# A change to a kernel

A Trainium2 kernel in raw Bass. Each change is traced through the code before it is run; then its result is given, and at the end why.

## The inputs

From the reference program:

~~~python
D_MODEL = 1024
BATCH = 1
SEQ = 128
DEPTH = 2
DEC_BATCH = 1
DEC_SEQ = 512
PAST_LEN = 128
GRID_W = 64
HEAD_DIM = 64
NA_HEADS = 8
NA_WIDTH = NA_HEADS * HEAD_DIM
FNET_GROUPS = 4
FNET_GROUP_DIM = 128
FNET_WIDTH = FNET_GROUPS * FNET_GROUP_DIM
WIN_ROWS = 8
WIN_COLS = 16
D_FF = 2816
N_SUB = 3
N_MOD = 3 * N_SUB
IN_WIDTH = 3 * NA_WIDTH + FNET_WIDTH + 2 * D_MODEL
Q_BLOCK = 128
ATTN_SCALE = HEAD_DIM ** -0.5
ALPHA = (2 * DEPTH) ** 0.25
BETA = (8 * DEPTH) ** -0.25
LN_EPS = 1e-5
NEG_INF = -1e30
kernel_name = 'hybrid_fnet_natten_macaron_deepnorm_step'
_drawn_inputs = setup_inputs
def setup_inputs(seed: int = 0) -> dict:
    key = jax.random.key(seed)
    ks = jax.random.split(key, 20)
    nrm = lambda k_, shape, s: jax.random.normal(k_, shape, jnp.float32) * s
    return {
        'x_prompt': nrm(ks[0], (BATCH, SEQ, D_MODEL), 1.0),
        'x_sample': nrm(ks[1], (DEC_BATCH, DEC_SEQ, D_MODEL), 1.0),
        'cache_k': nrm(ks[2], (DEC_BATCH, DEPTH, NA_HEADS, PAST_LEN, HEAD_DIM), 1.0),
        'cache_v': nrm(ks[3], (DEC_BATCH, DEPTH, NA_HEADS, PAST_LEN, HEAD_DIM), 1.0),
        'c': nrm(ks[4], (DEC_BATCH, D_MODEL), 1.0),
        'c_ctx': nrm(ks[5], (D_MODEL,), 1.0),
        'w_ada': nrm(ks[6], (DEPTH, D_MODEL, N_MOD * D_MODEL), 0.5 * D_MODEL ** -0.5),
        'b_ada': nrm(ks[7], (DEPTH, N_MOD * D_MODEL), 0.01),
        'ln_g': 1.0 + nrm(ks[8], (DEPTH, N_SUB, D_MODEL), 0.01),
        'ln_b': nrm(ks[9], (DEPTH, N_SUB, D_MODEL), 0.01),
        'w_ff1_up': nrm(ks[10], (DEPTH, D_MODEL, 2 * D_FF), D_MODEL ** -0.5),
        'w_ff1_down': nrm(ks[11], (DEPTH, D_FF, D_MODEL), BETA * D_FF ** -0.5),
        'w_in': nrm(ks[12], (DEPTH, D_MODEL, IN_WIDTH), D_MODEL ** -0.5),
        'rpb': nrm(ks[13], (DEPTH, NA_HEADS, 2 * WIN_ROWS - 1, 2 * WIN_COLS - 1), 0.02),
        'w_fourier': nrm(ks[14], (DEPTH, FNET_WIDTH, D_MODEL), BETA * FNET_WIDTH ** -0.5),
        'w_na_out': nrm(ks[15], (DEPTH, NA_WIDTH, D_MODEL), BETA * NA_WIDTH ** -0.5),
        'w_out': nrm(ks[16], (DEPTH, D_MODEL, D_MODEL), BETA * D_MODEL ** -0.5),
        'w_ff2_up': nrm(ks[17], (DEPTH, D_MODEL, 2 * D_FF), D_MODEL ** -0.5),
        'w_ff2_down': nrm(ks[18], (DEPTH, D_FF, D_MODEL), BETA * D_FF ** -0.5),
    }
def setup_inputs(seed=0):
    import zlib
    import numpy as np
    out = dict(_drawn_inputs(seed))
    spreads = {}
    factors = {'cache_k': 8.0, 'cache_v': 8.0, 'b_ada': 4.264, 'rpb': 8.0, 'w_na_out': 3.68}
    for name, (base, spread) in spreads.items():
        noise = np.random.default_rng([zlib.crc32(name.encode()), seed]).standard_normal(out[name].shape)
        drawn = base * np.exp(spread * noise) if base else spread * noise
        out[name] = __import__('jax').numpy.asarray(drawn.astype(out[name].dtype))
    for name, factor in factors.items():
        out[name] = (out[name] * factor).astype(out[name].dtype)
    return out
~~~

## The kernel

This version passes the check below. Parts that the changes do not touch are left out, as marked.

~~~python
import numpy as np
from contextlib import ExitStack
import concourse.bass as bass
import concourse.mybir as mybir
F32 = mybir.dt.float32
F32R = mybir.dt.float32r
BF16 = mybir.dt.bfloat16
ALU = mybir.AluOpType
ACT = mybir.ActivationFunctionType
AX_X = mybir.AxisListType.X
P = 128
D = 1024
KD = D // P
DEPTH = 2
LAT, CTX = 512, 128
T = LAT + CTX
HT = T // 2
FF = 2816
HEADS, HD = 8, 64
NA = HEADS * HD
GRID_W, ROWS = 64, LAT // 64
WIN = 16
# ... lines 23 to 28 left out
QTILE = 16
QB = GRID_W // QTILE
WCOLS = 32
# ... lines 32 to 34 left out
BIAS_OFF = (16, 8, 0)
TW = 48
# ... lines 37 to 40 left out
ADA_SUB = 3 * KD
TILES = 92
USES = 199
PIECES = 11
OPERANDS = (("part", 0), ("sum", 0), ("sum", 1), ("part", 1), ("sum", 2), ("sum", 3), ("part", 3))
SEVEN = 16
DOWN_PAIRS = (4, 2)
LATE_PAIRS = 1
BIAS_STEPS = {1: (0,), 2: (1,), 3: (2,), 4: (3,), 6: (4, 5)}
# ... lines 50 to 55 left out
class Count:
    def __init__(self, sem, per_layer, first=0):
        self.sem, self.per_layer, self.first = sem, per_layer, first
        self.base, self.n = first, 0
    def at(self, back=0):
        return self.base + (self.n - back)
    def next(self, k=1):
        self.n += k
        return self.at()
# ... lines 65 to 75 left out
def check_counts(counts):
    for c in counts:
        assert c.at() == c.first + DEPTH * c.per_layer, (c.sem, c.at(), c.first, c.per_layer)
def build(nc, a):
    ctx = ExitStack()
    with ctx:
        def sb(name, shape, dt=F32):
            return ctx.enter_context(nc.sbuf_tensor(name, shape, dt))
        def sem(name):
            return ctx.enter_context(nc.semaphore(name))
# ... lines 86 to 105 left out
        mods = [sb(f"mods{s}", [P, 2, ADA_SUB]) for s in range(3)]
# ... lines 107 to 112 left out
        def at(name, off, shape, dt=F32):
            size = 4 * int(np.prod(shape[1:]))
            assert off + size <= zone_bytes, (name, off + size)
            return nc.alloc_sbuf_tensor_at(name, shape, dt, offset=z0 + off)
# ... lines 117 to 120 left out
        std = at("std", 33280, [P, 2, HT])
        u32 = at("u32", 35840, [P, 8, HT])
# ... lines 123 to 127 left out
        sq = at("sq", 40960, [P, 4, HT])
# ... lines 129 to 155 left out
        def operand_source(r, j):
            kind, q = OPERANDS[j]
# ... lines 158 to 166 left out
        def kept_block(w, j):
            hi, lo = w
# ... lines 169 to 178 left out
        scol = at("scol", 49248, [P, KD, 2])
        first_w = [at(f"first_w{i}", off, [P, D])[:, :] for i, off in enumerate(
            (21504, 25600, 29696, 40960, 45056, *range(51200, 92160, 4096)))]
        first_w.append(ada_w[:, 1, :])
        first_row = [w.rearrange("p (k n) -> p k n", k=KD) for w in first_w[0:2 * ON_PE]]
# ... lines 184 to 190 stand in the diff
        pr = at("pr", 30848, [P, 4, 384])
        PT = at("PT", 36992, [P, 4, 384])
        PWl = at("PWl", 43136, [P, 2, LAT], F32R)
        CXh = at("CXh", 47232, [P, 2, 256], F32R)
        CXl = at("CXl", 49280, [P, 2, 256], F32R)
        odd = at("odd", 19456, [P, 2, HALFW])
        bm = at("bm", 51328, [P, 4, 384])
        Fh = at("Fh", 57472, [P, 5, 256], F32R)
        Fl = at("Fl", 62592, [P, 5, 256], F32R)
        OT = at("OT", 67712, [P, 4, T])
        y32 = at("y32", 77952, [P, 4, T])
        PWh = at("PWh", 88192, [P, 2, LAT], F32R)
# ... lines 203 to 210 left out
        def bank(u, b, lo, hi, p0=0, p1=P):
# ... lines 212 to 222 left out
        def heads_out(n):
            return psum[:, 4 + n % 2, 0:P]
        def piece_out(f, w):
            return psum[:, 6 + f % 2, 0:w]
        UNIT = [(h, QB) for h in range(4)] + [(2 * p + e, j) for p in range(2) for j in range(QB) for e in range(2)]
        STEPS = len(UNIT) // 2
# ... lines 229 to 241 left out
        s_gath = sem("bias_gathered")
# ... lines 243 to 263 left out
        s_dve = sem("vector_step")
# ... lines 265 to 277 left out
        s_xn = sem("normed")
        s_y = sem("post_norm_done")
        s_att = sem("attention_inputs")
        s_max = sem("max_ready")
        s_sc = sem("scores_ready")
# ... lines 283 to 288 stand in the diff
        s_pt = sem("probs_transposed")
        s_ptc = sem("probs_copied")
        s_mix = sem("branch_inputs_split")
        s_mrg = sem("merged_split")
        s_kv = sem("kv_stored")
# ... lines 294 to 311 left out
            nc.vector.sem_inc(s_stands["dve"], 1)
        s_stands = {e: sem("wait_taken_" + e) for e in ("pe", "act", "dve")}
        block = ctx.enter_context(nc.Block())
        def make(which, **other):
            per = dict(PER_LAYER)
# ... lines 317 to 323 stand in the diff
            first = dict(use=4, tile=1, ada=1, u=2 * KD, u32=2 * KD, mrg=4, add=1) | other
            return {k: Count(sems[k], per[k], first.get(k, 0)) for k in which}
        @block.sync
        def _(sp):
            def chunks_of(k):
                for j in range(2):
                    if k < ON_PE:
                        sp.dma_start(first_row[2 * k + j], a["ada_first"][j * ON_PE + k]).then_inc(s_ada0[k], 16)
                    else:
                        sp.dma_start(first_w[2 * k + j], a["ada"][j * KD + k]).then_inc(s_ada0[k], 16)
            def x_block(k):
                sp.dma_start(X[:, k, :], a["xT"][k]).then_inc(s_x[k], 16)
            def condition(v):
                sp.dma_start(csilu[:, v, :], a["c" if v == 0 else "c_ctx"].partition_broadcast(P)).then_inc(s_craw[v], 16)
            def first_tile(s):
                sp.dma_start(w_raw[:, s, :, :], a["wstream"][s]).then_inc(s_wload[s], 16)
# ... lines 340 to 354 left out
            sp.dma_start(ident[:, :], a["eye"]).then_inc(s_cst, 16)
            sp.dma_start(lng[:, :], a["lng"]).then_inc(s_cst, 16)
            sp.dma_start(lnb[:, :], a["lnb"]).then_inc(s_cst, 16)
            sp.dma_start(cst[:, :, :], a["dft_small"]).then_inc(s_cst, 16)
            for t in range(2, 20):
                sp.wait_ge(s_wsplit, t - 1)
# ... lines 361 to 369 stand in the diff
                    sp.dma_start(w_raw[:, s, :, :], a["wstream"][j * 2 + s]).then_inc(s_wload[s], 16)
            for h in range(2):
                for k in range(KD):
                    cols = slice(LAST_CUT * h, T if h else LAST_CUT)
                    sp.wait_ge(s_y, DEPTH * PER_LAYER["y"] - 2 * KD + (h * KD + k + 1))
                    sp.dma_start(a["yT"][k][:, cols], X[:, k, cols]).then_inc(s_out, 16)
            sp.wait_ge(s_out, 16 * 2 * KD)
        @block.tensor
        def _(pe):
            C = make("tile use full h u mean sum sqsum var att sc max scl pt ptc o of fill fev mix mrg opsplit prod snap tlow".split(), u=0)
            tile, use = C["tile"], C["use"]
            slot = [0]
# ... lines 382 to 435 left out
            def mean_of(u):
                pe.wait_ge(s_sum, C["sum"].next())
# ... lines 438 to 440 left out
            def variance_of(u):
                pe.wait_ge(s_sqsum, C["sqsum"].next())
# ... lines 443 to 475 left out
            def last_mean(u, h):
                pe.wait_ge(s_sum, C["sum"].next())
# ... lines 478 to 485 left out
            def last_variance(u, h):
                out = bank(u, 1, 0, last_width(h))
                if h == 0:
                    pe.wait_ge(s_sqsum, C["sqsum"].next())
                    mm = pe.matmul(out, ones[:, :], last_sqtotal[:, last_cols(h)], start=True, stop=True)
                else:
# ... lines 492 to 495 left out
                    for i in range(2):
                        pe.wait_ge(s_sq, DEPTH * PER_LAYER["sq"] - 1 + i)
# ... lines 498 to 542 left out
                over(pe, trips, [(tile, tiles_per), (use, uses_per), (C["full"], uses_per)]
                     + list(extra), body, pe_met)
# ... lines 545 to 577 left out
            def first_up():
# ... lines 579 to 582 left out
                late = [take(spare_f)]
# ... lines 584 to 591 left out
            def opening():
# ... lines 593 to 623 left out
                late = take(spare_f)
                one(late, 0, 2)
                one(late, 1)
                late = take(spare_h)
# ... lines 628 to 630 left out
            def seven_products(i):
# ... lines 632 to 636 left out
                for _ in range(2):
# ... lines 638 to 642 left out
                    for j, (out, mv, start, copied) in enumerate(order):
# ... lines 644 to 650 left out
                        hi, lo = operand(w_hi, j, slot[0]), operand(w_lo, j, slot[0])
# ... lines 652 to 691 left out
                        over(pe, size // 2, [(tile, 2), (use, 4), (C["prod"], 14), (C["opsplit"], 12), (C["snap"], 8)],
                             seven_products, pe_met)
# ... lines 694 to 704 left out
            def attention(hh):
# ... lines 706 to 820 left out
            def fourier_pieces():
# ... lines 822 to 834 left out
                def wave_piece(f, g, stored):
                    if g == 0:
                        held["w"] = [w.rearrange("p (k c) n -> p k (c n)", k=4) for w in vf_tiles.block(16)]
                        pe.wait_ge(s_fev, stored + 5)
# ... lines 839 to 859 left out
                def context_tokens(f, stored):
                    pe.wait_ge(s_fev, stored + f)
# ... lines 862 to 878 left out
            def mixing(first):
# ... lines 880 to 910 left out
                def gates(i):
                    tiles = Tiles()
                    for pair in range(2):
# ... lines 914 to 928 left out
                        if pair == 0:
                            pe.wait_ge(s_mix, C["mix"].at())
# ... lines 931 to 944 left out
                merged = C["mrg"].at()
                C["mrg"].next(2 * KD)
                def merged_ready(h, k):
                    pe.wait_ge(s_mrg, merged + (2 * k + 1 if h == 0 else 2 * KD))
                down_halves(KD, Mh, Ml, merged_ready, spare_o)
            pe.sem_inc(s_wstart, 1)
            for l in range(DEPTH):
                ffn(l > 0)
                mixing(l == 0)
                ffn(True, l == DEPTH - 1)
            assert slot[0] == 0
# ... lines 956 to 962 stand in the diff
                r = raw_slot[0]
                raw_slot[0] ^= 1
                if r == 0:
                    C["wraw"].next(16)
                act.wait_ge(s_wload[r], C["wraw"].at())
                C["whi"].next()
                act.wait_ge(s_wstart, C["whi"].at(back))
                if spare is None:
                    hi = w_hi[:, w_slot[0], :, :]
                    w_slot[0] ^= 1
                else:
                    hi = spare[0][:, :, :]
                act.activation(hi, w_raw[:, r, :, :], ACT.Copy).then_inc(s_whi, 1)
            op_raw = [0]
            def round_operand(j):
                if j == 0:
# ... lines 979 to 983 left out
                    act.wait_ge(s_wload[r], C["wraw"].at())
                    C["whi"].next()
                if OPERANDS[j][0] == "sum":
                    act.wait_ge(s_wsum, C["wsum"].next())
                act.activation(two_rows(operand(w_hi, j, w_slot[0])), operand_source(op_raw[0], j), ACT.Copy)\
                    .then_inc(s_ophi if j < 6 else s_whi, 1)
            def first_operands():
                act.wait_ge(s_wstart, C["whi"].at(-1))
                for j in range(4):
                    round_operand(j)
            def other_operands():
                act.wait_ge(s_wstart, C["whi"].at(-1))
                for j in range(4, 7):
                    round_operand(j)
            def copy_product(n, bank_):
                act.activation(snaps[:, n, :], bank_, ACT.Copy).then_inc(s_snap, 1)
                C["snap"].next()
            def seven_products(at, prepare):
                u = use_no[0]
                x, y = bank(u, 0, 0, HT), bank(u, 1, 0, HT)
                def product_done():
                    act.wait_ge(s_prod, C["prod"].next())
# ... lines 1006 to 1024 left out
                act.wait_ge(s_late, C["late"].next())
# ... lines 1026 to 1032 left out
                for h in (1, 0):
                    act.wait_ge(s_hsum, C["hsum"].next())
# ... lines 1035 to 1046 left out
            def round_token_sums(k):
                act.wait_ge(s_tsum, C["tsum"].next(6))
                act.activation(token_split(Th, k), snaps[:, :, :], ACT.Copy).then_inc(s_thi, 1)
# ... lines 1050 to 1068 left out
            def load_ada(chunk, s):
                act.dma_start(ada_w[:, s, :], a["ada"][chunk]).then_inc(s_aload[s], 16)
# ... lines 1071 to 1078 left out
            def last_squares(h):
                for k in range(KD):
                    act.wait_ge(s_xc, C["xc"].next())
                    if h == 0 and k >= 4:
                        act.wait_ge(s_added, C["added"].next())
                    slot = k % 4 if h == 0 else k
                    act.activation(last_sq[h][:, slot, :], X[:, k, last_cols(h)], ACT.Square).then_inc(s_sq, 1)
                    C["sq"].next()
                C["added"].next(2 if h == 0 else KD - 2)
            def last_deviation(u, h):
                act.wait_ge(s_var, C["var"].next())
# ... lines 1090 to 1093 left out
            def last_finish(l, s, h):
                for k in range(KD):
                    act.wait_ge(s_xn, C["xn"].next())
# ... lines 1097 to 1127 left out
            def deviation(u, h):
                act.wait_ge(s_var, C["var"].next())
                act.activation(std[:, h, :], bank(u, 1, 0, HT), ACT.Sqrt, bias=epsc[:, 0:1]).then_inc(s_std, 1)
# ... lines 1131 to 1133 left out
            def finish(l, s, h, between=None):
                for k in range(KD):
                    act.wait_ge(s_xn, C["xn"].next())
                    C["u32"].next()
                    if (l, s) != (DEPTH - 1, 2):
# ... lines 1139 to 1143 left out
                        act.wait_ge(s_u32, C["u32"].at())
# ... lines 1145 to 1152 left out
            def last_products(l, s, spares, more, late):
# ... lines 1154 to 1164 left out
                act.wait_ge(s_mods, C["mods"].next())
# ... lines 1166 to 1172 left out
            def gate_half():
                u = use_no[0]
                act.wait_ge(s_full, C["full"].next())
# ... lines 1176 to 1196 left out
            def opening():
                def first_input(h, k):
# ... lines 1199 to 1210 left out
                    act.activation(Uh[:, k, h * HT:(h + 1) * HT], u32_opening(h, k), ACT.Copy).then_inc(s_fu, 1)
# ... lines 1212 to 1240 left out
            def ffn(l, s):
# ... lines 1242 to 1260 left out
                        skip(KD)
                    if group == 1:
                        down_tiles(DOWN_PAIRS)
                        skip(KD)
                if s and l == DEPTH - 1:
# ... lines 1266 to 1273 stand in the diff
                            act.wait_ge(s_max, C["max"].next())
# ... lines 1275 to 1292 stand in the diff
                    act.wait_ge(s_full, C["full"].next())
                if t < 3:
                    i = act.activation(V[0:64, 4 + t, :], bank(use_no[0], b, 0, 256, 64, 128), ACT.Copy)
                if 0 < t < 4:
                    i = act.activation(V[64:128, 3 + t, :], bank(use_no[0], b, 0, 256, 0, 64), ACT.Copy)
                if t < 4:
                    i.then_inc(s_func, 1)
                    C["func"].next()
                if (t, paired) != (0, True):
# ... lines 1302 to 1308 stand in the diff
                    act.dma_start(dst, src).then_inc(s_att, 16)
                    C["att"].next(16)
            def store_context(l, hh):
                act.wait_ge(s_free, use.at())
                act.dma_start(a["new_k"][l * 2 + hh], kT[:, :, LAT:T]).then_inc(s_kv, 16)
                act.dma_start(a["new_v"][l * 2 + hh], V[:, 7, :]).then_inc(s_kv, 16)
                C["kv"].next(32)
            def mixing(l):
                round_tile(1, spare_v)
# ... lines 1318 to 1324 stand in the diff
                finish(l, 0, 1, {3: [lambda: value_copies(0, True)], 5: [lambda: value_copies(1, True)]})
                skip(4)
                round_tile()
                ada_pair()
# ... lines 1329 to 1335 stand in the diff
                act.wait_ge(s_free, use.at(-1))
                attention_inputs(l, 1)
                skip(2)
                round_tile()
                ada_pair()
# ... lines 1341 to 1347 stand in the diff
                            round_tile()
                            for h in range(2):
                                u = use_no[0]
                                act.wait_ge(s_full, C["full"].next())
                                act.wait_ge(s_mrg, C["mrg"].at(3))
                                C["mrg"].next()
# ... lines 1354 to 1364 left out
                over(act, 2, [(use, 16), (C["full"], 16), (C["func"], 8), (C["mrg"], 8), (C["ada"], 8),
                              (C["wraw"], 48), (C["whi"], 6)], gates, act_met)
                use_no[0] = start + 32
                last_products(l, 1, spare_o, True, 0)
            for l in range(DEPTH):
                ffn(l, 0)
                mixing(l)
                ffn(l, 2)
            check_counts(C.values())
            act.wait_ge(s_kv, DEPTH * PER_LAYER["kv"])
# ... lines 1375 to 1381 stand in the diff
            def low_tile(spare=None):
                r = raw_slot[0]
                raw_slot[0] ^= 1
                if spare is None:
                    hi, lo = w_hi[:, w_slot[0], :, :], w_lo[:, w_slot[0], :, :]
                    w_slot[0] ^= 1
                elif spare[1] is not None:
                    hi, lo = [w[:, :, :] for w in spare]
                dve.wait_ge(s_whi, C["whi"].next())
                if spare is not None and spare[1] is None:
                    lo = u_rows[:, :, HT:HT + 256].rearrange("p (a b) n -> p a b n", a=2)[:, :, 0:4, :]
                    dve.tensor_tensor(lo, in_rows(w_raw[:, r, :, :]), in_rows(spare[0][:, :, :]).bitcast(F32),
                                      ALU.subtract).then_inc(s_wsplit, 1)
                else:
                    dve.tensor_tensor(lo, w_raw[:, r, :, :], hi.bitcast(F32), ALU.subtract).then_inc(s_wsplit, 1)
            op_raw = [0]
            def low_operand(j):
# ... lines 1399 to 1401 left out
                if j < 6:
                    dve.wait_ge(s_ophi, C["ophi"].next())
                    C["opsplit"].next()
                else:
                    dve.wait_ge(s_whi, C["whi"].next())
# ... lines 1407 to 1409 left out
            def weight_sums():
                r = op_raw[0]
                dve.wait_ge(s_opsplit, C["opsplit"].at())
                mark(dve.tensor_tensor(part_sum(0), part(r, 2), part(r, 3), ALU.add), "wsum")
                dve.wait_ge(s_wsum, C["wsum"].at())
                mark(dve.tensor_tensor(part_sum(1), part_sum(0), part(r, 0), ALU.subtract), "wsum")
                mark(dve.tensor_tensor(part_sum(2), part(r, 0), part(r, 2), ALU.subtract), "wsum")
                dve.wait_ge(s_wsum, C["wsum"].at(1))
                mark(dve.tensor_tensor(part_sum(3), part(r, 1), part_sum(1), ALU.subtract), "wsum")
# ... lines 1419 to 1423 left out
            def token_sums(k):
# ... lines 1425 to 1430 left out
                    mark(dve.tensor_tensor(out, a, b, op), "tsum")
                    return C["tsum"].at()
                dve.wait_ge(s_u, C["u"].at())
                if C["tlow"].at():
                    dve.wait_ge(s_tlow, C["tlow"].at())
# ... lines 1436 to 1441 left out
            def split_token_sums(k):
                dve.wait_ge(s_thi, C["thi"].next())
# ... lines 1444 to 1446 left out
            def link(i):
                i.then_inc(s_dve, 1)
                dve.wait_ge(s_dve, C["dve"].next())
            def mark(i, name):
                i.then_inc(C[name].sem, 1)
                C[name].next()
# ... lines 1453 to 1456 left out
            def ada_pair(target, where, loaded, at=None):
                for s in range(2):
# ... lines 1459 to 1465 left out
                    dve.wait_ge(s_adone, C["ada"].at())
# ... lines 1467 to 1473 left out
            def finish_mods(m, q, ln=None):
# ... lines 1475 to 1486 left out
                dve.wait_ge(s_mods, C["mods"].at())
            def split_u(h, k):
                dve.wait_ge(s_u32, C["u32"].next())
# ... lines 1490 to 1493 left out
            def add_pair(m, h, pair):
                u, acc = use_no[0], total[:, h, :]
                dve.wait_ge(s_full, C["full"].next())
# ... lines 1497 to 1519 left out
                    mark(dve.tensor_tensor(x, x, bank(u, 0, 0, HT), ALU.subtract), "xc")
# ... lines 1521 to 1542 left out
                    mark(dve.tensor_tensor(x, x, std[:, h, :], ALU.mult), "xn")
# ... lines 1544 to 1589 left out
                    mark(dve.tensor_tensor(acc, acc, x0, ALU.add), "sum")
# ... lines 1591 to 1614 left out
                    mark(dve.tensor_tensor(x, x, bank(u, 0, 0, last_width(h)), ALU.subtract), "xc")
# ... lines 1616 to 1648 left out
                    mark(dve.tensor_tensor(x, x, last_std[:, last_cols(h)], ALU.mult), "xn")
# ... lines 1650 to 1693 left out
            def down_of_six(m, next_pair, finish):
                next_pair()
                finish()
                first = {1: low_tile, 2: lambda: token_sums(2), 3: low_tile, 4: lambda: token_sums(3),
# ... lines 1698 to 1714 left out
            def hidden(b, at, h):
                dve.wait_ge(s_free, use.at())
                hh, hl = [t[:, at, h * HT:(h + 1) * HT] for t in (Hh, Hl)]
                if not isinstance(at, int):
                    hh, hl = [t.rearrange("p a n -> p (a n)") for t in (hh, hl)]
# ... lines 1720 to 1725 left out
                mark(dve.tensor_tensor(hf[:, h, :], sg[:, h, :], hf[:, h, :], ALU.mult), "hsum")
            def hidden_low(at, h):
                hh, hl = [t[:, at, h * HT:(h + 1) * HT] for t in (Hh, Hl)]
# ... lines 1729 to 1737 left out
                mark(dve.tensor_tensor(hf[:, 0, :], snaps[:, 0, :], z, ALU.add), "add")
                dve.wait_ge(s_snap, C["snap"].at(-4))
                mark(dve.tensor_tensor(snaps[:, 3, :], snaps[:, 3, :], snaps[:, 1, :], ALU.add), "late")
# ... lines 1741 to 1746 left out
                mark(dve.tensor_tensor(hf[:, 1, :], snaps[:, 2, :], y, ALU.add), "add")
# ... lines 1748 to 1780 left out
            def opening(chunks):
# ... lines 1782 to 1788 left out
                def first_low(k):
                    for h in range(2):
                        cols = slice(h * HT, (h + 1) * HT)
                        dve.wait_ge(s_fu, 2 * k + h + 1)
                        dve.tensor_tensor(Ul[:, k, cols], u32_opening(h, k), Uh[:, k, cols].bitcast(F32),
                                          ALU.subtract).then_inc(s_u, 1)
# ... lines 1795 to 1855 left out
            def ffn(l, s):
# ... lines 1857 to 1869 left out
                for group, size in enumerate(GROUPS):
                    done = EARLY * (group == 0)
                    if group == 0:
                        dve.wait_ge(s_wstart, l * TILES + (TILES - 33) * (s == 2) + EARLY + 2)
# ... lines 1874 to 1899 left out
            def attention(hh):
                bias_at = {}
                for n in range(STEPS + 2):
                    if 1 <= n <= STEPS:
                        for b in units(n - 1):
                            dve.wait_ge(s_exp, C["exp"].next())
                            dve.reciprocal(stat[:, b % 8, 3:4], stat[:, b % 8, 2:3]).then_inc(s_dve, 1)
                            C["dve"].next()
                        for b in units(n - 1):
                            dve.wait_ge(s_dve, C["dve"].at(1 - b % 2))
# ... lines 1910 to 1912 left out
                    if n < STEPS:
                        for i in units(n):
                            h, j = UNIT[i]
                            w = width(i)
                            if i >= 4:
                                dve.wait_ge(s_pt, C["pt"].next())
                            dve.wait_ge(s_sc, C["sc"].next())
                            b = bm[:, 0, 256:384]
                            if j < QB:
                                g, slot = bias_of(h, j)
                                dve.wait_ge(s_dve, bias_at[g])
                                b = bm[:, slot, :]
                            mark(dve.tensor_tensor_reduce(pr[:, i % 4, 0:w], scores(i, w), b, 1.0, BIG, ALU.add, ALU.min,
                                                          stat[:, i % 8, 0:1]), "max")
                    if 1 <= n <= PIECES:
# ... lines 1928 to 1946 stand in the diff
                use_no[0] += -use_no[0] % 4
# ... lines 1948 to 1966 stand in the diff
            def mirrored(y, even, odd, temp):
                link(dve.tensor_copy(temp, odd))
                dve.tensor_tensor(y[:, 8:260], even[:, 4:HALFW], temp[:, 4:HALFW], ALU.add)
                dve.tensor_tensor(y[:, 511:259:-1], even[:, 4:HALFW], temp[:, 4:HALFW], ALU.subtract)
                dve.tensor_tensor(y[:, 1:4], even[:, 1:4], temp[:, 1:4], ALU.add)
                dve.tensor_tensor(y[:, 7:4:-1], even[:, 1:4], temp[:, 1:4], ALU.subtract)
                return dve.tensor_copy(y[:, 0:1], even[:, 0:1])
            def rows(dst, h, scale):
                dve.wait_ge(s_full, C["full"].next())
# ... lines 1976 to 1979 left out
            def later_query_rows(h):
                dve.wait_ge(s_full, C["full"].next())
# ... lines 1982 to 1985 left out
            def low_query():
                r = raw_slot[0]
                raw_slot[0] ^= 1
                dve.wait_ge(s_whi, C["whi"].next())
                dve.tensor_tensor(query_lo[1][:, :, :], w_raw[:, r, 12:16, :], query_hi[:, 12:16, :].bitcast(F32),
                                  ALU.subtract)
                dve.tensor_tensor(query_lo[0][:, :, :], w_raw[:, r, 0:12, :], query_hi[:, 0:12, :].bitcast(F32),
                                  ALU.subtract).then_inc(s_wsplit, 1)
            def value(t, paired=False):
                b = t if paired else 0
                if b == 0:
                    dve.wait_ge(s_full, C["full"].next())
# ... lines 1998 to 2002 left out
            def mixing(l):
# ... lines 2004 to 2020 left out
                for hh in range(2):
                    if hh == 1:
                        low_tile()
                        gate_pair(1)
                        for m in range(2):
                            u = use_no[0]
                            dve.wait_ge(s_full, C["full"].next())
# ... lines 2028 to 2037 left out
                    dve.wait_ge(s_kv, C["kv"].next(32))
                dve.wait_ge(s_of, C["of"].at())
                split_from(OT[:, :, :], Oh[:, :, :], Ol[:, :, :])
                link(dve.tensor_copy(Yh[:, :, :], y32[:, :, :]))
                mark(dve.tensor_tensor(Yl[:, :, :], y32[:, :, :], Yh[:, :, :].bitcast(F32), ALU.subtract), "mix")
                base = C["ada"].n - l * (3 * ADA_SUB)
                def gates(i):
                    for pair in range(2):
# ... lines 2046 to 2058 left out
                        for m in range(2):
                            for h in range(2):
                                u = use_no[0]
                                s = sig[:, m * 2 + h, :, :]
                                dve.wait_ge(s_full, C["full"].next())
# ... lines 2064 to 2070 left out
                                mark(dve.tensor_tensor(ml, s[:, 0, :], mh.bitcast(F32), ALU.subtract), "mrg")
# ... lines 2072 to 2079 left out
            dve.sem_inc(s_mrg, 4)
            dve.memset(ones[:, :], 1.0 / D)
            dve.memset(epsc[:, :], LN_EPS).then_inc(s_init, 1)
            for l in range(DEPTH):
                ffn(l, 0)
                mixing(l)
                ffn(l, 2)
            C["dve"].next(2 * KD + 1)
            check_counts(C.values())
NORMS = 3 * 2 * KD
UNITS = HEADS * (QB + 1)
# ... lines 2091 to 2098 stand in the diff
def weight_stream(w):
    deg = 2 * np.pi / LAT
    tok = (np.arange(LAT) % ROWS) * GRID_W + np.arange(LAT) // ROWS
    ang = deg * ((tok[:, None] * tok[None, :]) % LAT)
    wave = np.concatenate([np.cos(ang)[:, FREQS + [4]], np.sin(ang)[:, FREQS[1:]]], axis=1) / np.sqrt(LAT * P)
    wave = wave.astype(np.float32).reshape(4, P, LAT).transpose(1, 0, 2).reshape(P, 16, P)
    tiles = []
    def blocks(bs):
        for i in range(0, len(bs), 16):
            tiles.append(np.stack(bs[i:i + 16], axis=1))
    def ffn(up, dn):
        first = 0
# ... lines 2111 to 2120 left out
        for hh in range(2):
# ... lines 2122 to 2135 left out
    assert len(tiles) == DEPTH * TILES
    return np.stack(tiles)
def window_masks():
    out = np.zeros((P, 3, WCOLS, ROWS), np.float32)
    for kind, j in ((0, 0), (1, 1), (2, 3)):
        for c in range(QTILE):
            first = min(max(QTILE * j + c - WIN // 2, 0), GRID_W - WIN)
            for t in range(WCOLS):
# ... lines 2144 to 2149 stand in the diff
OUTS = {"yT": (KD, P, T), "new_k": (2 * DEPTH, P, 2, P), "new_v": (2 * DEPTH, P, 256)}
def arrays_of(x):
    lat = x["x_sample"][0].reshape(ROWS, GRID_W, D).transpose(1, 0, 2).reshape(LAT, D)
    tokens = np.concatenate([lat, x["x_prompt"][0]], axis=0)
    ck = x["cache_k"][0].reshape(DEPTH, 4, 2, P, HD).transpose(0, 2, 4, 1, 3).reshape(DEPTH, P, 4, P)
    cv = x["cache_v"][0].reshape(DEPTH, 2, 4, P, HD).transpose(0, 1, 3, 2, 4).reshape(2 * DEPTH, P, 256)
    ada = x["w_ada"].transpose(0, 2, 1).reshape(DEPTH * 3 * ADA_SUB, P, D)
    ada_first = x["w_ada"][0][:, 0:FIRST_ADA * P].reshape(KD, P, FIRST_ADA, P).transpose(2, 1, 0, 3)
    ada_first = ada_first.reshape(2, KD, P, KD, P)[:, 0:ON_PE].reshape(2 * ON_PE, P, KD, P)
    bada = x["b_ada"].reshape(DEPTH * 3 * ADA_SUB, P)
    return {
        "xT": np.ascontiguousarray(tokens.T).reshape(KD, P, T),
        "c": x["c"][0], "c_ctx": x["c_ctx"],
        "ccol": np.ascontiguousarray(np.stack([x["c"][0], x["c_ctx"]]).reshape(2, KD, P).transpose(2, 1, 0)),
        "ada_first": np.ascontiguousarray(ada_first),
        "wstream": weight_stream(x),
        "ada": np.concatenate([ada, np.zeros((FIRST_ADA + 1, P, D), np.float32)]),
# ... lines 2167 to 2173 stand in the diff
def program(nc, arrays):
# ... lines 2175 to 2182 stand in the diff
    y_s = y[:LAT].reshape(GRID_W, ROWS, D).transpose(1, 0, 2).reshape(1, LAT, D)
    y_p = y[LAT:].reshape(1, CTX, D)
    nk = np.asarray(r["new_k"]).reshape(DEPTH, 2, 2, HD, 2, P).transpose(0, 1, 4, 2, 5, 3)
    nv = np.asarray(r["new_v"]).reshape(DEPTH, 2, P, 4, HD).transpose(0, 1, 3, 2, 4)
    shape = (1, DEPTH, HEADS, P, HD)
    return tuple(np.ascontiguousarray(v) for v in (y_p, y_s, nk.reshape(shape), nv.reshape(shape)))
def kernel(**inputs):
    import concourse.bacc as _bacc
    from concourse.bass_utils import run_bass_kernel_spmd as _run
    arrays = arrays_of({n: np.asarray(v) for n, v in inputs.items()})
    arrays = {n: np.ascontiguousarray(v) for n, v in arrays.items()}
# ... lines 2194 to 2197 left out
~~~

## The check

Each version is built for the chip and then run in the instruction-level simulator with its race detector on. The run must end, and the outputs must be finite and agree with the reference within bounds. A version can fail by a data race, a semaphore race, a deadlock, NaN or inf, wrong values, a read of memory that it has not written, or a refusal by the build. The simulator fills memory that was never written with NaN and refuses most reads of bytes that still belong to an earlier tile.

## Change 1, to the kernel above

~~~diff
--- before.py
+++ after.py
@@ -184,7 +184,7 @@
         qT = at("qT", 0, [P, 2, T])
         kT = at("kT", 5120, [P, 2, T])
         V = at("V", 10240, [P, 9, 256])
-        G = at("G", 19456, [P, 4, ROWS, TW])
+        G = at("G", 19456, [P, 4, TW * ROWS])
         ckT = at("ckT", 25600, [P, 4, P])
         mask = at("mask", 27648, [P, 3, 256])
         stat = at("stat", 30720, [P, 8, 4])
@@ -283,6 +283,7 @@
         s_exp = sem("exp_done")
         s_o = sem("head_output_ready")
         s_scl = sem("probs_scaled")
+        s_fhi = sem("fourier_piece_rounded")
         s_of = sem("head_output_stored")
         s_fill = sem("fourier_piece_ready")
         s_fev = sem("fourier_piece_stored")
@@ -317,7 +318,7 @@
             sems = dict(
                 tile=s_wstart, use=s_free, full=s_full, func=s_func, h=s_h, mods=s_mods, u32=s_u32,
                 sum=s_sum, added=s_added, sqsum=s_sqsum, var=s_var, std=s_std, u=s_u, mean=s_mean, xc=s_xc, sq=s_sq, xn=s_xn, y=s_y, att=s_att, max=s_max, scl=s_scl,
-                sc=s_sc, exp=s_exp, of=s_of, fill=s_fill, fev=s_fev, pt=s_pt, ptc=s_ptc, o=s_o, mix=s_mix, mrg=s_mrg,
+                sc=s_sc, exp=s_exp, of=s_of, fill=s_fill, fev=s_fev, fhi=s_fhi, pt=s_pt, ptc=s_ptc, o=s_o, mix=s_mix, mrg=s_mrg,
                 kv=s_kv, ada=s_adone, dve=s_dve, wraw=s_wload[0], whi=s_whi, wsum=s_wsum,
                 ophi=s_ophi, opsplit=s_opsplit, prod=s_prod, snap=s_snap, late=s_late, add=s_add, hsum=s_hsum, hhi=s_hhi,
                 tsum=s_tsum, thi=s_thi, tlow=s_tlow)
@@ -361,9 +362,9 @@
                 sp.dma_start(w_raw[:, t % 2, :, :], a["wstream"][t]).then_inc(s_wload[t % 2], 16)
                 if t >= 4:
                     c = t - 4
-                    for r in range(ROWS):
-                        src = a["rpb"][:, ROWS - 1 - r:2 * ROWS - 1 - r, QTILE - 1 - c:QTILE - 1 - c + TW]
-                        sp.dma_start(a["gath"][:, c * ROWS + r, :, :], src).then_inc(s_gath, 16)
+                    first = (QTILE - 1 - c) * ROWS
+                    sp.dma_start(a["gath"][:, c * ROWS:(c + 1) * ROWS, :], a["rpb"][:, :, first:first + TW * ROWS])\
+                        .then_inc(s_gath, 16)
             with sp.Fori(10, DEPTH * TILES // 2) as j:
                 for s in range(2):
                     sp.wait_ge(s_wsplit, j * 2 + (s - 1))
@@ -956,7 +957,7 @@
             check_counts(C.values())
         @block.scalar
         def _(act):
-            C = make("use full func mods u32 u xc sq added var std xn y att max exp pt ptc o mrg ada kv wraw whi wsum prod snap late add hsum tsum".split())
+            C = make("use full func mods u32 u xc sq added var std xn y att max exp pt ptc o of fill fhi mrg ada kv wraw whi wsum prod snap late add hsum tsum".split())
             use = C["use"]
             w_slot, raw_slot = [0], [0]
             def round_tile(back=0, spare=None):
@@ -1266,8 +1267,10 @@
                     last_sublayer(l, s, [spare_f, spare_g], LATE_PAIRS)
                 else:
                     last_products(l, s, [spare_f, spare_g], True, LATE_PAIRS)
-            def attention():
-                for n in range(STEPS + 1):
+            def attention(hh):
+                for n in range(STEPS + 2):
+                    if 1 <= n <= PIECES:
+                        round_piece(n - 1)
                     if n < STEPS:
                         for i in units(n):
                             w = width(i)
@@ -1275,18 +1278,35 @@
                             act.activation(pr[:, i % 4, 0:w], pr[:, i % 4, 0:w], ACT.Exp, bias=stat[:, i % 8, 0:1],
                                            scale=-1.0, accum_out=stat[:, i % 8, 2:3]).then_inc(s_exp, 1)
                             C["exp"].next()
-                    if n >= 1:
+                    if 1 <= n <= STEPS:
                         for b in units(n - 1):
                             w = width(b)
                             act.wait_ge(s_pt, C["pt"].next())
                             if b >= 4 and b % 2 == 0:
-                                act.wait_ge(s_o, C["o"].next())
+                                act.wait_ge(s_o, C["o"].at(-(n - 2)))
                             act.activation(PT[:, b % 4, 0:w], turned(b, 0, w), ACT.Copy).then_inc(s_ptc, 1)
                             C["ptc"].next()
+                    if n >= 2:
+                        h, j = UNIT[2 * n - 4]
+                        act.wait_ge(s_o, C["o"].at(-(n - 1)))
+                        act.activation(OT[:, 2 * hh + h // 2, j * P:(j + 1) * P], heads_out(n), ACT.Copy).then_inc(s_of, 1)
+                        C["of"].next()
                     if n in (1, 5):
                         round_tile()
-                C["o"].next(2)
+                C["o"].next(STEPS)
                 use_no[0] += -use_no[0] % 4
+            def round_piece(f):
+                act.wait_ge(s_fill, C["fill"].next())
+                if f < 5:
+                    hi, src = Fh[:, f, :], piece_out(f, 256)
+                elif f in (5, 6):
+                    hi, src = PWh[:, f - 5, :], piece_out(f, LAT)
+                elif f == 9:
+                    hi, src = CXh[:, :, :], piece_out(f, LAT).rearrange("p (g n) -> p g n", g=2)
+                else:
+                    return
+                act.activation(hi, src, ACT.Copy).then_inc(s_fhi, 1)
+                C["fhi"].next()
             def value_copies(t, paired=False):
                 b = t if paired else 0
                 if b == 0:
@@ -1302,7 +1322,7 @@
                     use.next()
                     use_no[0] += 1
             def attention_inputs(l, hh):
-                srcs = [(G[:, :, :, :], a["gath_lh"][l * 2 + hh]), (V[:, 8, :], a["cv"][l * 2 + hh])]
+                srcs = [(G[:, :, :], a["gath_lh"][l * 2 + hh]), (V[:, 8, :], a["cv"][l * 2 + hh])]
                 if hh == 0:
                     srcs += [(ckT[:, :, :], a["ck"][l]), (mask[:, :, :], a["mask"])]
                 for dst, src in srcs:
@@ -1318,7 +1338,7 @@
                 round_tile(2, (query_hi, None))
                 squares(1)
                 skip(2)
-                act.wait_ge(s_gath, 16 * P)
+                act.wait_ge(s_gath, 16 * QTILE)
                 act.wait_ge(s_free, use.at())
                 deviation(use_no[0], 1)
                 attention_inputs(l, 0)
@@ -1329,7 +1349,7 @@
                 for t in range(2, 5):
                     value_copies(t)
                 store_context(l, 0)
-                attention()
+                attention(0)
                 round_tile()
                 ada_pair()
                 ada_pair()
@@ -1341,7 +1361,7 @@
                 for t in range(5):
                     value_copies(t)
                 store_context(l, 1)
-                attention()
+                attention(1)
                 def gates(i):
                     for pair in range(2):
                         for m in range(2):
@@ -1375,7 +1395,7 @@
             act.wait_ge(s_aload[0], (DEPTH * 3 * ADA_SUB // 2 + 1) * 16)
         @block.vector
         def _(dve):
-            C = make("use full func h mods u32 u mean sum sq sqsum added std xc xn att kv max sc exp scl of fill fev pt o mix mrg ada dve whi ophi opsplit wsum prod snap late add hsum hhi tsum thi tlow".split())
+            C = make("use full func h mods u32 u mean sum sq sqsum added std xc xn att kv max sc exp scl of fhi fill fev pt o mix mrg ada dve whi ophi opsplit wsum prod snap late add hsum hhi tsum thi tlow".split())
             use = C["use"]
             use_no = [0]
             w_slot, raw_slot = [0], [0]
@@ -1928,19 +1948,18 @@
                         store_piece(hh, n - 1)
                     if n == 1:
                         dve.wait_ge(s_att, C["att"].next(64 if hh == 0 else 32))
+                    if n in BIAS_STEPS:
+                        dve.wait_ge(s_max, C["max"].at())
                     for step in BIAS_STEPS.get(n, ()):
                         p, kind = divmod(step, 3)
                         for h in (2 * p, 2 * p + 1):
-                            g = G[:, h, :, BIAS_OFF[kind]:BIAS_OFF[kind] + WCOLS].rearrange("p r t -> p t r")
+                            g = G[:, h, BIAS_OFF[kind] * ROWS:(BIAS_OFF[kind] + WCOLS) * ROWS]
                             slot = 2 * (step % 2) + h % 2
-                            dve.tensor_tensor(bm[:, slot, 0:256].rearrange("p (t r) -> p t r", r=ROWS),
-                                              mask[:, kind, :].rearrange("p (t r) -> p t r", r=ROWS), g,
-                                              ALU.subtract).then_inc(s_dve, 1)
+                            dve.tensor_tensor(bm[:, slot, 0:256], mask[:, kind, :], g, ALU.subtract).then_inc(s_dve, 1)
                             bias_at[step] = C["dve"].next()
                     if n >= 2:
-                        h, j = UNIT[2 * n - 4]
-                        dve.wait_ge(s_o, C["o"].next())
-                        mark(dve.tensor_copy(OT[:, 2 * hh + h // 2, j * P:(j + 1) * P], heads_out(n)), "of")
+                        C["o"].next()
+                        C["of"].next()
                     if n in (2, 5):
                         low_tile()
                 C["pt"].next(4)
@@ -1948,19 +1967,22 @@
             def store_piece(hh, f):
                 dve.wait_ge(s_fill, C["fill"].next())
                 if f < 5:
-                    i = split_from(piece_out(f, 256), Fh[:, f, :], Fl[:, f, :])
+                    i = low_piece(piece_out(f, 256), Fh[:, f, :], Fl[:, f, :])
                 elif f in (5, 6):
-                    i = split_from(piece_out(f, LAT), PWh[:, f - 5, :], PWl[:, f - 5, :])
+                    i = low_piece(piece_out(f, LAT), PWh[:, f - 5, :], PWl[:, f - 5, :])
                 elif f in (7, 8):
                     i = mirrored(y32[:, 2 * hh + (f - 7), :], piece_out(f, HALFW), piece_out(f, LAT)[:, HALFW:LAT],
                                  odd[:, f % 2, :])
                 elif f == 9:
-                    i = split_from(piece_out(f, LAT).rearrange("p (g n) -> p g n", g=2), CXh[:, :, :], CXl[:, :, :])
+                    i = low_piece(piece_out(f, LAT).rearrange("p (g n) -> p g n", g=2), CXh[:, :, :], CXl[:, :, :])
                 else:
                     dve.tensor_copy(y32[:, 2 * hh:2 * hh + 2, 4], psum[:, 6 + f % 2, 256:258])
                     i = dve.tensor_copy(y32[:, 2 * hh:2 * hh + 2, LAT:T],
                                         piece_out(f, 256).rearrange("p (g n) -> p g n", g=2))
                 mark(i, "fev")
+            def low_piece(src, hi, lo):
+                dve.wait_ge(s_fhi, C["fhi"].next())
+                return dve.tensor_tensor(lo, src, hi.bitcast(F32), ALU.subtract)
             def split_from(src, hi, lo):
                 link(dve.tensor_copy(hi, src))
                 return dve.tensor_tensor(lo, src, hi.bitcast(F32), ALU.subtract)
@@ -2091,8 +2113,8 @@
 PER_LAYER = dict(
     tile=TILES, use=USES, full=USES - 6 - 4 * SEVEN, func=112, h=88, mods=3, u32=NORMS, u=NORMS, mean=6, sum=6, sqsum=6,
     added=6 * (KD - 2), var=6, std=6, xc=NORMS, sq=NORMS, xn=NORMS, y=NORMS, att=96, sc=UNITS, max=UNITS, exp=UNITS, scl=UNITS,
-    pt=UNITS, ptc=UNITS, o=UNITS // 2, of=UNITS // 2, fill=2 * PIECES, fev=2 * PIECES, mix=1, mrg=2 * KD, kv=64,
-    ada=3 * ADA_SUB, dve=352, wraw=8 * TILES, whi=TILES, wsum=8 * SEVEN, ophi=12 * SEVEN, opsplit=12 * SEVEN,
+    pt=UNITS, ptc=UNITS, o=UNITS // 2, of=UNITS // 2, fill=2 * PIECES, fev=2 * PIECES, fhi=16, mix=1, mrg=2 * KD, kv=64,
+    ada=3 * ADA_SUB, dve=336, wraw=8 * TILES, whi=TILES, wsum=8 * SEVEN, ophi=12 * SEVEN, opsplit=12 * SEVEN,
     prod=14 * SEVEN, snap=8 * SEVEN, late=2 * SEVEN, hsum=4 * SEVEN, hhi=4 * SEVEN, add=4 * SEVEN, tsum=48, thi=8, tlow=8)
 def block(w, k, m):
     return w[k * P:(k + 1) * P, m * P:(m + 1) * P]
@@ -2144,6 +2166,10 @@
                 if not first <= KEY0[j] + t < first + WIN:
                     out[c * ROWS:(c + 1) * ROWS, kind, t, :] = MASKED
     return out.reshape(P, 3, WCOLS * ROWS)
+def bias_rows(rpb):
+    wide = np.pad(rpb.reshape(DEPTH * HEADS, 2 * ROWS - 1, 2 * WIN - 1), ((0, 0), (0, 0), (16, 17)))
+    rows = [wide[:, ROWS - 1 - r:2 * ROWS - 1 - r].transpose(0, 2, 1) for r in range(ROWS)]
+    return np.ascontiguousarray(np.stack(rows, axis=1)).reshape(DEPTH * HEADS, ROWS, -1)
 def small_waves():
     ang = 2 * np.pi / P * (np.outer(np.arange(P), np.arange(P)) % P)
     return np.stack([np.cos(ang), -np.sin(ang), np.cos(ang) / P, np.sin(ang) / P], axis=1).astype(np.float32)
@@ -2167,7 +2193,7 @@
         "bada": np.ascontiguousarray(np.concatenate([bada, np.zeros((ADA_SUB, P), np.float32)]).T),
         "lng": np.ascontiguousarray(x["ln_g"].reshape(DEPTH * 3 * KD, P).T),
         "lnb": np.ascontiguousarray(x["ln_b"].reshape(DEPTH * 3 * KD, P).T),
-        "rpb": np.pad(x["rpb"].reshape(DEPTH * HEADS, 2 * ROWS - 1, 2 * WIN - 1), ((0, 0), (0, 0), (16, 17))),
+        "rpb": bias_rows(x["rpb"]),
         "ck": np.ascontiguousarray(ck), "cv": np.ascontiguousarray(cv),
         "dft_small": small_waves(), "eye": np.eye(P, dtype=np.float32), "mask": window_masks(),
     }
@@ -2175,8 +2201,8 @@
     a = {n: nc.dram_tensor("in_" + n, v.shape, F32, kind="ExternalInput").ap() for n, v in arrays.items()}
     for n, shape in OUTS.items():
         a[n] = nc.dram_tensor(n, shape, F32, kind="ExternalOutput").ap()
-    a["gath"] = nc.dram_tensor("gath", (DEPTH * HEADS, P, ROWS, TW), F32, kind="Internal").ap()
-    a["gath_lh"] = a["gath"].rearrange("(q h) p r t -> q p h r t", h=4)
+    a["gath"] = nc.dram_tensor("gath", (DEPTH * HEADS, P, TW * ROWS), F32, kind="Internal").ap()
+    a["gath_lh"] = a["gath"].rearrange("(q h) p n -> q p h n", h=4)
     build(nc, a)
 def outputs_of(r):
     y = np.asarray(r["yT"]).reshape(D, T).T
~~~

### Trace

1. The hunks in order:
 - G becomes [P, 4, 384] at zone offset 19456.
 - Semaphore s_fhi is added, and the `sems` dict gains fhi.
 - SP gathers the bias with one DMA per column c instead of eight.
 - ACT gains the counters of, fill, fhi.
 - ACT attention runs STEPS+2 trips, with `round_piece` (PSUM banks 6/7 to Fh, PWh, CXh) and head output copies (banks 4/5 to OT).
 - attention_inputs takes the new G shape; the s_gath wait becomes 16*QTILE; calls pass hh.
 - DVE gains the fhi counter, a self wait on s_max before bias writes, flat bias operands and `low_piece`, and loses the OT copies.
 - PER_LAYER gets fhi=16 and dve=336.
 - `bias_rows` builds the host array, and gath becomes (16, 128, 384).

2. G bytes: 4*384*4 = 6144, and 19456+6144 = 25600, where ckT starts. Before it was 4*8*48 floats, the same. The neighbours do not move.

3. Host bias layout. `wide` has columns 31+16+17 = 64. For r, rows 7-r to 15-r give 8 rows; the transpose gives (16, 64, 8); the stack on axis 1 and the reshape give (16, 8, 512). Element (h, r, t*8+r') is wide[h, 7-r+r', t]. The SP source starts at (15-c)*8: c=0 gives 120 to 504, within 512; c=7 gives 64 to 448; c=15 gives 0 to 384. Destination rows c*8 to c*8+8 of gath take shape (16, 8, 384) on both sides. The old value at (c*8+r, r', t) was rpb row 7-r+r', column 15-c+t, so the new one is its transpose in (t, r').

4. Does the reader agree on t-major order? `G[:, h, BIAS_OFF[kind] * ROWS:(BIAS_OFF[kind] + WCOLS) * ROWS]` covers 128..384, 64..320 and 0..256, all within 384 and 256 long. The mask is reshaped as `WCOLS * ROWS`, t-major, and bm was already written as "(t r)". All three flat operands line up.

5. The s_gath count: t from 4 to 19 gives 16 DMAs of 16 each, 256. `act.wait_ge(s_gath, 16 * QTILE)` asks 256, the full total, so all gathers have landed. The Trainium skill's DMA page says that only the full increment means the data has landed, and this wait takes it for every DMA. `gath_lh` is (q, p, h, n), sliced to (128, 4, 384), equal to G.

6. Counters. UNIT has 4+16 = 20 entries, so STEPS = 10, and both loops run n = 0..11. On ACT, of gets one increment for n = 2..11, 10 per half and 20 per layer, equal to UNITS//2 = 20. Fill: n = 1..11 gives 11 per half. fhi: f = 0..4, 5, 6, 9 is 8 per half, 16 per layer. DVE loses one link for each of those 8 pieces, 16 per layer: 352-16 = 336. o on ACT: `C["o"].next(STEPS)` gives 20 per layer. DVE's o and of advance for n = 2..11, also 20. check_counts holds for these.

7. Are the ACT waits on s_o still right with `at(-k)`? at(back) = base+n-back, so at(-(n-2)) is start+n-2. Old code took next() first at n=3 and reached start+1; new n=3 gives start+1, n=10 gives start+8. PT slot b%4 is last read by the head product of step n-3, the (n-2)th output. Head output: n=2 waits start+1, n=11 waits start+10, with UNIT[0]=(0,4) going to columns 512..640 and UNIT[18] the last pair. Same values as the old DVE wait.

8. Banks 4/5: ACT reads heads_out(n), then increments s_of. Only ACT raises s_of now, since the DVE mark is gone. PE's waits before reusing banks 4/5 stand in left-out lines; the counter's meaning (output n stored) is unchanged. DVE reads OT in `split_from(OT...)` after `dve.wait_ge(s_of, C["of"].at())`, which was there already and now carries the cross-engine order.

9. Banks 6/7: could ACT and DVE read one bank at once? The Trainium skill's PSUM page counts read against read as a collision. ACT reads piece f after fill f; DVE reads it in `low_piece` only after s_fhi. Pieces 7, 8 and 10 return on ACT without a read. Against the older piece f-2 in the same bank: PE could fill f only once fev had covered f-2, and fev is raised by DVE at the end of its reads. PE's overwrite after fev also covers ACT's read, because DVE took fhi before raising fev. No collision appears.

10. Is Fh/PWh/CXh visible to PE? PE waits s_fev (`stored + 5`, `stored + f`), raised after the DVE instruction that waited on s_fhi. ACT's write is ordered through it. Write after read from the first half: fill comes from later matmuls, which complete in order after those that read Fh. For older zone users, ACT reaches round_piece(0) only after exp of step 0, which followed DVE's s_max there. Exact aliases in left-out lines cannot be listed.

11. Deadlock: ACT now waits for fill f=n-1 before exp n and before ptc(n-1). Could piece n-1 depend on either? DVE at step n stores piece n-1 before step n+1, where exp n turns into scl; a piece waiting on scl n would already hang. ptc(n-1) is the new edge: a piece n-1 placed in PE's stream behind the head product of step n-1 would hang. That product's output is consumed at trip n+1 (`UNIT[2 * n - 4]`), suggesting a later place, but PE's order is in left-out lines. Within printed lines, piece f waits for at most fev f, from DVE trip f, which needs exp only up to f-1 and max f, and max f has no need of ACT's trip f+1. For n=6, piece 5 waits for five stored pieces, the last at DVE n=5, with no cycle.

12. The weight tiles: ACT rounds at n=1 and 5, DVE takes low parts at n=2 and 5. ACT at n=5 first waits for output 4, the product of step 3, whose PT copy was made at ACT n=4. DVE needs no low_tile 5 for that in printed code. No cycle.

13. DVE self wait on `C["max"].at()`: at n=1 it is 4 over the start, all marks already issued by DVE, so it completes. It orders rewriting bm after its readers. For n=6, steps 4 and 5 write slots 0,1 and 2,3 after all earlier max. Later units then read through `bias_at`.

14. odd shares G's bytes from 19456. Pieces 7 and 8 use it at DVE n=8 and 9, after the last G read at n=6. The next G load on ACT follows fill of piece 10, whose bank required piece 8 stored. That closes the reload, more firmly than before.

15. Removed DVE waits on s_o: what hung on them? pr rewriting has s_pt, stat has s_exp, and next-half rows wait s_full from later matmuls. Nothing printed loses its order.

16. Operand legality: ACT reads PSUM fp32 and writes F32R in SBUF; DVE has one PSUM input and one SBUF input, within the one-PSUM-input rule. CXh's rearranged source is (P, 2, 256), matching.

17. Weighing: no fault is found in printed lines. The riskiest new access is ACT's read of banks 6/7 beside DVE, closed by `dve.wait_ge(s_fhi, C["fhi"].next())`. The remaining doubt is PE's hidden order of pieces against head products. The forecast is that the version passes.

Verdict before the run: it passes the check (chance of passing: 86 in 100).

### Result

The version passed the check. It also gave the right result on a Trainium2 chip.

## Why change 1 passed

A near version failed with a data race:

~~~text
RaceCondition: Single-core race (core 0)
WRITE(bm_116) without proper synchronization with prior op READ(bm_116) which is DVE instruction #803, but this WRITE is only synchronized with DVE instructions through #800.
Prior Instruction I-19921 : DVE TENSOR_TENSOR_REDUCE_ADD_MIN wait:S[vector_step]>=94 out=[dt.float32@pr_110_set:[[1536, 128], [1, 384]], dt.float32@stat_109_set:[[32, 128], [1, 1]]] in=[dt.float32@psum_set:[[4096, 128], [1, 384]], dt.float32@bm_116_set+768:[[1536, 128], [1, 384]], 300000000000000000000000000000000000000, 1] isa_opcode=174 verify=True op_name=TENSOR_TENSOR_REDUCE_ADD_MIN rd1_en=True subdim=0 shape=CustomDveShape.TTSS imm2=0.0 row=2 perf_max=0 stateful=False 
[cut]
~~~

From that version to this one:

~~~diff
--- before.py
+++ after.py
@@ -1949,4 +1949,6 @@
                     if n == 1:
                         dve.wait_ge(s_att, C["att"].next(64 if hh == 0 else 32))
+                    if n in BIAS_STEPS:
+                        dve.wait_ge(s_max, C["max"].at())
                     for step in BIAS_STEPS.get(n, ()):
                         p, kind = divmod(step, 3)
~~~

The fragile place is the rewriting of `bm` on DVE. Steps 3 and 5 write slots 2 and 3 at n=4 and n=6, and the same trips' `tensor_tensor_reduce` has just read those slots: units with j=2 read step 1's bias at n=4, and units with j=0 of the second pair read step 3's at n=6. `bias_of` is left out; the message below confirms slot 2 for the read at n=4, and the read at n=6 is inferred.

In the old kernel `store_piece` ran in between. For pieces 0 to 5 its `split_from` held `link(dve.tensor_copy(hi, src))`, a wait on a DVE instruction later than the reads. The change moves that rounding to ACT, and `low_piece` waits only on `s_fhi`, which orders nothing on DVE after the reads. `dve.wait_ge(s_max, C["max"].at())` replaces the lost wait: the reads themselves raise s_max, so they have finished.

The near version lacks exactly that wait and its `if n in BIAS_STEPS:`. Its message names a WRITE of bm against the READ by DVE #803, synchronized only through #800. The read is at bm+768, which is slot 2 (768/384). The read also writes `stat` at offset 0, that is slot 0, so `i % 8` is 0: this is unit 8, read at n=4. Unit 12, at n=6, would write `stat` at offset 16.

The deciding rule comes from the message: on DVE, a write after a read of the same bytes needs a wait or an explicit drain that covers the read. Whether the near version would misbehave on the chip: not run.

The trace in hindsight. The forecast was right. Step 13 decided it: it names the self wait on s_max and says that it orders rewriting bm after its readers.

Step 15 looked only at what hung on the removed s_o waits and passed over the removed links, which were what had protected bm; step 13 covers the gap without saying so. The last step ranked the shared read of banks 6/7 as riskiest, while the near run failed on bm.

Steps 8, 9, 11 and 14 leaned on PE lines that are left out. The pass settles step 11's doubt about a cycle and step 10's about aliases for this version, and the chip run gave the right result.

To carry over. When a change moves a copy to another engine and drops its same-engine wait, list every later write on the old engine that relied on that wait, and check that each has a wait covering the last reads of its buffer.
